# Attention head pairs moved from 64-row matmuls to zero-padded 128-row matmuls, with matching limits on early buffer allocation in the scheduler

A Trainium2 kernel in Tile, reviewed for correctness before it was run.

## The reference

~~~python
import jax, jax.numpy as jnp
from jax import lax
import numpy as np
D_MODEL = 1024
BATCH = 1
SEQ = 512
DEPTH = 2
N_MEM = 256
EPS = 1e-6
A_WIDTH = D_MODEL // 2
A_CONV = 3
B_HEADS = 8
B_HEAD_DIM = D_MODEL // (2 * B_HEADS)
DILATED_PATTERN = ((128, 1), (512, 4), (2048, 16))
C_HEADS = 8
C_HEAD_DIM = D_MODEL // C_HEADS
C_CONV = 4
C_CHUNK = 64
X_HEADS = 4
X_HEAD_DIM = 64
D_FF = 2816
N_EXPERTS = 8
TOP_K = 2
D_FF_EXPERT = D_FF // 2
N_EVEN = (DEPTH + 1) // 2
N_ODD = DEPTH // 2
kernel_name = 'hybrid_conv_dilated_deltanet_moe_block'
def rms_norm(x, g):
    xf = x.astype(jnp.float32)
    y = xf * lax.rsqrt(jnp.mean(xf * xf, axis=-1, keepdims=True) + EPS)
    return (y * g.astype(jnp.float32)).astype(x.dtype)
def l2_norm(x):
    xf = x.astype(jnp.float32)
    return xf * lax.rsqrt(jnp.sum(xf * xf, axis=-1, keepdims=True) + EPS)
def causal_dwconv(x, w):
    k = w.shape[0]
    return lax.conv_general_dilated(x, w[:, None, :], window_strides=(1,), padding=[(k - 1, 0)],
                                    dimension_numbers=('NWC', 'WIO', 'NWC'),
                                    feature_group_count=x.shape[-1])
def banded_attention(q, k, v, w):
    n, L, h, hd = q.shape
    nb = -(-L // w)
    pad = nb * w - L
    q = jnp.pad(q, ((0, 0), (0, pad), (0, 0), (0, 0))).reshape(n, nb, w, h, hd)
    k = jnp.pad(k, ((0, 0), (w, pad), (0, 0), (0, 0))).reshape(n, nb + 1, w, h, hd)
    v = jnp.pad(v, ((0, 0), (w, pad), (0, 0), (0, 0))).reshape(n, nb + 1, w, h, hd)
    k2 = jnp.concatenate([k[:, :-1], k[:, 1:]], axis=2)
    v2 = jnp.concatenate([v[:, :-1], v[:, 1:]], axis=2)
    s = jnp.einsum('nbqhd,nbkhd->nbhqk', q, k2).astype(jnp.float32) * (hd ** -0.5)
    qi = jnp.arange(w)[:, None]
    kj = jnp.arange(2 * w)[None, :]
    dist = qi + w - kj
    kpos = jnp.arange(nb)[:, None, None] * w + kj[None] - w
    valid = (dist >= 0) & (dist <= w) & (kpos >= 0)
    s = jnp.where(valid[None, :, None], s, -jnp.inf)
    m = jnp.max(s, axis=-1, keepdims=True)
    p = jnp.exp(s - m)
    den = jnp.sum(p, axis=-1)
    o = jnp.einsum('nbhqk,nbkhd->nbqhd', p, v2.astype(jnp.float32))
    o = o / jnp.moveaxis(den, 2, 3)[..., None]
    lse = m[..., 0] + jnp.log(den)
    o = o.reshape(n, nb * w, h, hd)[:, :L]
    lse = jnp.moveaxis(lse, 2, 3).reshape(n, nb * w, h)[:, :L]
    return o, lse
def dilated_attention(q, k, v):
    b, s, h, hd = q.shape
    outs, lses = [], []
    for window, d in DILATED_PATTERN:
        L = s // d
        def to_sub(t):
            return t.reshape(b, L, d, h, hd).transpose(0, 2, 1, 3, 4).reshape(b * d, L, h, hd)
        o, lse = banded_attention(to_sub(q), to_sub(k), to_sub(v), window // d)
        outs.append(o.reshape(b, d, L, h, hd).transpose(0, 2, 1, 3, 4).reshape(b, s, h, hd))
        lses.append(lse.reshape(b, d, L, h).transpose(0, 2, 1, 3).reshape(b, s, h))
    wts = jax.nn.softmax(jnp.stack(lses), axis=0)
    return jnp.einsum('gbsh,gbshd->bshd', wts, jnp.stack(outs))
def conv_dilated_mixer(u, w_in, conv_w, q_g, k_g, w_out):
    b, s, _ = u.shape
    gb, gc, xc, q, k, v = jnp.split(u @ w_in, 6, axis=-1)
    a = gb * causal_dwconv(gc * xc, conv_w)
    q = rms_norm(q.reshape(b, s, B_HEADS, B_HEAD_DIM), q_g)
    k = rms_norm(k.reshape(b, s, B_HEADS, B_HEAD_DIM), k_g)
    v = v.reshape(b, s, B_HEADS, B_HEAD_DIM)
    o = dilated_attention(q, k, v).astype(u.dtype).reshape(b, s, B_HEADS * B_HEAD_DIM)
    return jnp.concatenate([a, o], axis=-1) @ w_out
def gated_delta_rule(q, k, v, beta, g):
    b, s, h, dk = q.shape
    dv = v.shape[-1]
    nc = s // C_CHUNK
    def chunk(t):
        t = t.astype(jnp.float32).reshape((b, nc, C_CHUNK) + t.shape[2:])
        return jnp.moveaxis(t, 3, 2)
    q = chunk(l2_norm(q)) * (dk ** -0.5)
    k = chunk(l2_norm(k))
    v = chunk(v)
    beta = chunk(beta)
    gc = jnp.cumsum(chunk(g), axis=-1)
    causal = jnp.tril(jnp.ones((C_CHUNK, C_CHUNK), dtype=bool))
    strict = jnp.tril(jnp.ones((C_CHUNK, C_CHUNK), dtype=bool), -1)
    decay = jnp.exp(jnp.where(causal, gc[..., :, None] - gc[..., None, :], -jnp.inf))
    kk = jnp.einsum('bnhid,bnhjd->bnhij', k, k)
    a_mat = jnp.where(strict, beta[..., :, None] * kk * decay, 0.0) + jnp.eye(C_CHUNK, dtype=jnp.float32)
    u = lax.linalg.triangular_solve(a_mat, v * beta[..., None], left_side=True, lower=True, unit_diagonal=True)
    w = lax.linalg.triangular_solve(a_mat, k * (beta * jnp.exp(gc))[..., None], left_side=True, lower=True,
                                    unit_diagonal=True)
    attn = jnp.einsum('bnhid,bnhjd->bnhij', q, k) * decay
    q_dec = q * jnp.exp(gc)[..., None]
    k_dec = k * jnp.exp(gc[..., -1:] - gc)[..., None]
    g_last = jnp.exp(gc[..., -1])
    def step(state, inp):
        qd, kd, uc, wc, at, gl = inp
        v_new = uc - jnp.einsum('bhcd,bhde->bhce', wc, state)
        o = jnp.einsum('bhcd,bhde->bhce', qd, state) + jnp.einsum('bhij,bhje->bhie', at, v_new)
        state = state * gl[..., None, None] + jnp.einsum('bhcd,bhce->bhde', kd, v_new)
        return state, o
    xs = (jnp.moveaxis(q_dec, 1, 0), jnp.moveaxis(k_dec, 1, 0), jnp.moveaxis(u, 1, 0),
          jnp.moveaxis(w, 1, 0), jnp.moveaxis(attn, 1, 0), jnp.moveaxis(g_last, 1, 0))
    state0 = jnp.zeros((b, h, dk, dv), jnp.float32)
    _, o = lax.scan(step, state0, xs)
    return jnp.moveaxis(jnp.moveaxis(o, 0, 1), 2, 3).reshape(b, s, h, dv)
def deltanet_mixer(u, w_in, conv_w, a_log, dt_bias, o_g, w_out):
    b, s, _ = u.shape
    proj = u @ w_in
    qkv, gate, bb, aa = jnp.split(proj, [3 * D_MODEL, 4 * D_MODEL, 4 * D_MODEL + C_HEADS], axis=-1)
    qkv = jax.nn.silu(causal_dwconv(qkv, conv_w))
    q, k, v = [t.reshape(b, s, C_HEADS, C_HEAD_DIM) for t in jnp.split(qkv, 3, axis=-1)]
    beta = jax.nn.sigmoid(bb.astype(jnp.float32))
    g = -jnp.exp(a_log.astype(jnp.float32)) * jax.nn.softplus(aa.astype(jnp.float32) + dt_bias.astype(jnp.float32))
    o = gated_delta_rule(q, k, v, beta, g)
    o = rms_norm(o, o_g).astype(u.dtype) * jax.nn.silu(gate.reshape(b, s, C_HEADS, C_HEAD_DIM))
    return o.reshape(b, s, C_HEADS * C_HEAD_DIM) @ w_out
def memory_cross_attention(u, mem_n, w_q, w_kv, q_g, k_g, w_o):
    b, s, _ = u.shape
    m = mem_n.shape[1]
    q = rms_norm((u @ w_q).reshape(b, s, X_HEADS, X_HEAD_DIM), q_g)
    k, v = jnp.split(mem_n @ w_kv, 2, axis=-1)
    k = rms_norm(k.reshape(b, m, X_HEADS, X_HEAD_DIM), k_g)
    v = v.reshape(b, m, X_HEADS, X_HEAD_DIM)
    sc = jnp.einsum('bshd,bmhd->bhsm', q, k).astype(jnp.float32) * (X_HEAD_DIM ** -0.5)
    p = jax.nn.softmax(sc, axis=-1).astype(v.dtype)
    o = jnp.einsum('bhsm,bmhd->bshd', p, v).reshape(b, s, X_HEADS * X_HEAD_DIM)
    return o @ w_o
def swiglu(u, w_gu, w_down):
    gt, up = jnp.split(u @ w_gu, 2, axis=-1)
    return (jax.nn.silu(gt) * up) @ w_down
def moe_swiglu(u, router, w_gu, w_down):
    logits = (u @ router).astype(jnp.float32)
    top_val, top_idx = lax.top_k(logits, TOP_K)
    top_w = jax.nn.softmax(top_val, axis=-1)
    combine = jnp.sum(jax.nn.one_hot(top_idx, N_EXPERTS, dtype=jnp.float32) * top_w[..., None], axis=-2)
    y = jnp.zeros_like(u)
    for e in range(N_EXPERTS):
        y = y + combine[..., e:e + 1].astype(u.dtype) * swiglu(u, w_gu[e], w_down[e])
    return y
def setup_inputs(seed: int = 0) -> dict:
    key = jax.random.key(seed)
    ks = iter(jax.random.split(key, 40))
    def nrm(shape, scale):
        return jax.random.normal(next(ks), shape, jnp.float32) * scale
    def gain(shape):
        return 1.0 + 0.02 * jax.random.normal(next(ks), shape, jnp.float32)
    d = D_MODEL
    dt = jnp.exp(jax.random.uniform(next(ks), (N_ODD, C_HEADS), jnp.float32, np.log(1e-3), np.log(1e-1)))
    return {
        'x': nrm((BATCH, SEQ, d), 1.0),
        'mem': nrm((BATCH, N_MEM, d), 1.0),
        'norm_mix': gain((DEPTH, d)),
        'norm_xattn': gain((DEPTH, d)),
        'norm_mem': gain((DEPTH, d)),
        'norm_ffn': gain((DEPTH, d)),
        'ev_w_in': nrm((N_EVEN, d, 3 * A_WIDTH + 3 * B_HEADS * B_HEAD_DIM), d ** -0.5),
        'ev_conv': nrm((N_EVEN, A_CONV, A_WIDTH), A_CONV ** -0.5),
        'ev_q_norm': gain((N_EVEN, B_HEAD_DIM)),
        'ev_k_norm': gain((N_EVEN, B_HEAD_DIM)),
        'ev_w_out': nrm((N_EVEN, A_WIDTH + B_HEADS * B_HEAD_DIM, d), (A_WIDTH + B_HEADS * B_HEAD_DIM) ** -0.5),
        'od_w_in': nrm((N_ODD, d, 4 * C_HEADS * C_HEAD_DIM + 2 * C_HEADS), d ** -0.5),
        'od_conv': nrm((N_ODD, C_CONV, 3 * C_HEADS * C_HEAD_DIM), C_CONV ** -0.5),
        'od_a_log': jnp.log(jax.random.uniform(next(ks), (N_ODD, C_HEADS), jnp.float32, 1.0, 16.0)),
        'od_dt_bias': jnp.log(jnp.expm1(dt)),
        'od_o_norm': gain((N_ODD, C_HEAD_DIM)),
        'od_w_out': nrm((N_ODD, C_HEADS * C_HEAD_DIM, d), (C_HEADS * C_HEAD_DIM) ** -0.5),
        'xa_w_q': nrm((DEPTH, d, X_HEADS * X_HEAD_DIM), d ** -0.5),
        'xa_w_kv': nrm((DEPTH, d, 2 * X_HEADS * X_HEAD_DIM), d ** -0.5),
        'xa_q_norm': gain((DEPTH, X_HEAD_DIM)),
        'xa_k_norm': gain((DEPTH, X_HEAD_DIM)),
        'xa_w_o': nrm((DEPTH, X_HEADS * X_HEAD_DIM, d), (X_HEADS * X_HEAD_DIM) ** -0.5),
        'ff_w_gu': nrm((N_EVEN, d, 2 * D_FF), d ** -0.5),
        'ff_w_down': nrm((N_EVEN, D_FF, d), D_FF ** -0.5),
        'moe_router': nrm((N_ODD, d, N_EXPERTS), d ** -0.5),
        'moe_w_gu': nrm((N_ODD, N_EXPERTS, d, 2 * D_FF_EXPERT), d ** -0.5),
        'moe_w_down': nrm((N_ODD, N_EXPERTS, D_FF_EXPERT, d), D_FF_EXPERT ** -0.5),
    }
def reference(x, mem, norm_mix, norm_xattn, norm_mem, norm_ffn,
              ev_w_in, ev_conv, ev_q_norm, ev_k_norm, ev_w_out,
              od_w_in, od_conv, od_a_log, od_dt_bias, od_o_norm, od_w_out,
              xa_w_q, xa_w_kv, xa_q_norm, xa_k_norm, xa_w_o,
              ff_w_gu, ff_w_down, moe_router, moe_w_gu, moe_w_down):
    h = x
    for layer in range(DEPTH):
        i = layer // 2
        u = rms_norm(h, norm_mix[layer])
        if layer % 2 == 0:
            h = h + conv_dilated_mixer(u, ev_w_in[i], ev_conv[i], ev_q_norm[i], ev_k_norm[i], ev_w_out[i])
        else:
            h = h + deltanet_mixer(u, od_w_in[i], od_conv[i], od_a_log[i], od_dt_bias[i], od_o_norm[i], od_w_out[i])
        h = h + memory_cross_attention(rms_norm(h, norm_xattn[layer]), rms_norm(mem, norm_mem[layer]),
                                       xa_w_q[layer], xa_w_kv[layer], xa_q_norm[layer], xa_k_norm[layer],
                                       xa_w_o[layer])
        u = rms_norm(h, norm_ffn[layer])
        if layer % 2 == 0:
            h = h + swiglu(u, ff_w_gu[i], ff_w_down[i])
        else:
            h = h + moe_swiglu(u, moe_router[i], moe_w_gu[i], moe_w_down[i])
    return h
_drawn_inputs = setup_inputs
def setup_inputs(seed=0):
    import zlib
    import numpy as np
    out = dict(_drawn_inputs(seed))
    spreads = {}
    factors = {'norm_xattn': 5.409,
     'norm_mem': 3.091,
     'ev_q_norm': 3.533,
     'ev_k_norm': 4.976,
     'xa_q_norm': 4.47,
     'xa_k_norm': 3.021,
     'norm_ffn': 2.899,
     'od_o_norm': 4.646}
    for name, (base, spread) in spreads.items():
        noise = np.random.default_rng([zlib.crc32(name.encode()), seed]).standard_normal(out[name].shape)
        drawn = base * np.exp(spread * noise) if base else spread * noise
        out[name] = __import__('jax').numpy.asarray(drawn.astype(out[name].dtype))
    for name, factor in factors.items():
        out[name] = (out[name] * factor).astype(out[name].dtype)
    return out
~~~

## The kernel before

This version passed the check below.

Parts that the change does not touch are left out, as marked.

~~~python
import bisect
import heapq
from contextlib import ExitStack
import numpy as np
import concourse.bacc
import concourse.bass as bass
import concourse.tile as tile
from concourse import bass_utils, mybir
from concourse._compat import with_exitstack
F32 = mybir.dt.float32
F32R = mybir.dt.float32r
I32 = mybir.dt.int32
U32 = mybir.dt.uint32
AF = mybir.ActivationFunctionType
ALU = mybir.AluOpType
AX = mybir.AxisListType
PSUM = bass.MemoryType.PSUM
DRAM = bass.MemoryType.DRAM
P = 128
S = 512
D = 1024
NT = 4
KD = 8
EPS = 1e-6
MEMN = 256
HB, HDB = 8, 64
HX = 4
HC = 8
FJ = 22
HF = FJ // 2
NE = 8
EJ = 11
CAPS = (160, 168, 152, 144, 136, 128, 128, 128)
TURN = (0, 5, 1, 6, 2, 3, 4, 7)
CMAX = max(P, *CAPS)
CAP = CAPS[0]
ROWS = S + CMAX
SL = S + 192
KEY0 = float(1 << 20)
NEG = -1.0e30
# ... lines 41 to 46 left out
class Arena:
    def __init__(self, units):
        self.units, self.used, self.at = units, [False] * units, [-1.0] * units
    def find(self, n):
        best = None
        for u in range(0, self.units - n + 1, n):
# ... lines 53 to 58 left out
            key = (-near, max(self.at[u:u + n]))
            if best is None or key < best[0]:
                best = key, u
        return None if best is None else best[1]
# ... lines 63 to 65 left out
            self.used[u:u + n] = [True] * n
        return u
    def free(self, u, n, now):
        self.used[u:u + n] = [False] * n
        self.at[u:u + n] = [now] * n
class Queue:
    ENG = ("pe", "act", "dve", "pool", "sp")
    LAT = {("act", "dve"): 140.0, ("dve", "pe"): 250.0, ("pe", "act"): 200.0, ("act", "pe"): 290.0,
           ("pe", "dve"): 200.0, ("dve", "act"): 130.0, ("pool", "dve"): 60.0, ("dve", "dve"): 127.0,
           ("act", "act"): 200.0, ("pe", "pe"): 3.0}
    DMALAT = 850.0
    TICK = 10240.0 / 3
    TUNE = ((1.2, 2000, 8, 0), (1.5, 500, 2, 1), (0.5, 2000, 0, 0), (1.5, 500, 2, 1), (1.5, 500, 2, 1), (0.3, 500, 4, 2), (1.5, 500, 2, 1))
    def __init__(self, tc, plan=None):
        self.tc, nc, self.plan = tc, tc.nc, plan
        self.slots, self.orders = {}, []
        self.real = {"pe": nc.tensor, "act": nc.scalar, "dve": nc.vector, "pool": nc.gpsimd, "sp": nc.sync}
        for e in self.ENG:
            setattr(self, e, _Engine(self, e))
        self.ops = []
        self.tiles = {}
        self.names = set()
        self.hist = {}
        self.marks = []
        self.base = None
    def tile(self, pool, cls, cap, shape, dtype, name, group=None, gcap=None):
        assert name not in self.names
        self.names.add(name)
        if self.plan is not None and cls == "m":
            return self.view(name, shape, dtype, self.plan[0][name])
        size = 1
        tag = cls if self.plan is None or cap == 1 else f"{cls}_{self.plan[0][name]}"
        if cls == "m":
            n = int(np.prod(shape[1:]))
            size = 1 if n <= 512 else 2 if n <= 1024 else 4
            tag = f"m{size}"
        t = pool.tile(shape, dtype, tag=tag, name=name, bufs=cap if tag == cls else 1)
        self.tiles[t.tensor.name] = {"cls": (cls, cap), "grp": (group, gcap) if group else None, "name": name, "size": size}
        return t
    def view(self, name, shape, dtype, u):
        n = int(np.prod(shape[1:]))
        nc = self.tc.nc
        if self.base is None:
            self.base = nc.bump_sbuf(UNITS * 2048)
        t = nc.alloc_sbuf_tensor_at("m_" + name, [P, n], dtype, offset=self.base[0] + u * 2048)
        v = t.ap()[:shape[0]]
        if len(shape) > 2:
            ax = "abcd"[:len(shape) - 1]
            v = v.rearrange(f"p ({' '.join(ax)}) -> p {' '.join(ax)}", **dict(zip(ax[:-1], shape[1:-1])))
        return v
    @staticmethod
    def _region(ap):
        name = ap.tensor.name
        if ap.space in (PSUM, DRAM):
            return name, None
        dims = [(int(s), int(n)) for s, n in ap.ap]
        off = int(ap.offset)
        pst, pn = dims[0]
        base = off % pst if pst else off
        p0 = off // pst if pst else 0
        segs = [(base, base + 1)]
        for st, n in reversed(dims[1:]):
            if st == 0 or n == 1:
                continue
            if len(segs) == 1 and segs[0][1] - segs[0][0] >= st:
                segs = [(segs[0][0], segs[0][1] + st * (n - 1))]
            elif len(segs) * n <= 32:
# ... lines 133 to 137 left out
    def _overlap(a, b):
        if a is None or b is None:
            return True
        if a[0] >= b[1] or b[0] >= a[1]:
            return False
        return any(x0 < y1 and y0 < x1 for x0, x1 in a[2] for y0, y1 in b[2])
    def record(self, eng, meth, args, kw):
        if self.plan is not None:
            kw.pop("behind", None)
            self.ops.append({"eng": eng, "meth": meth, "args": args, "kw": kw})
            return len(self.ops) - 1
        outs, ins = [], []
        behind = kw.pop("behind", None)
        deps = set()
        for i, v in enumerate(args):
            if isinstance(v, Later):
                deps.add(v.after)
                v = v.like
            if isinstance(v, bass.AP):
                (outs if i == 0 else ins).append(v)
        for k, v in kw.items():
            if isinstance(v, bass.IndirectOffsetOnAxis):
                ins.append(v.ap)
            elif isinstance(v, bass.AP):
                (outs if k in ("out", "accum_out") else ins).append(v)
        i = len(self.ops)
# ... lines 164 to 188 left out
    @staticmethod
    def _free(ap):
        n = 1
        for _, c in list(ap.ap)[1:]:
            n *= int(c)
        return n
    def _cost(self, eng, meth, args, kw, outs, ins):
        if meth == "load_index":
            return (500.0, 0.0)
# ... lines 198 to 236 left out
        return 100 + 2.4 * n
    def _pe_run(self, now, cols, rows, load):
        left, frac = max(cols, load), cols / max(cols, load)
        t = now
# ... lines 241 to 255 left out
    def flush(self):
        ops = self.ops
        N = len(ops)
        if self.plan is None:
            self._schedule(ops)
        else:
            before = {}
            for i in self.plan[1].pop(0):
# ... lines 264 to 269 left out
                if o["eng"] in before:
                    self.tc.add_manual_dep(r.ins, before[o["eng"]], mybir.DependencyInfo(
# ... lines 272 to 277 left out
    def _schedule(self, ops):
        N = len(ops)
        part = [bisect.bisect_right(self.marks, i) for i in range(N)]
        tune = lambda i: self.TUNE[part[i]]
        first, last = {}, {}
        for i, o in enumerate(ops):
            for t in o["tiles"]:
                first.setdefault(t, i)
# ... lines 286 to 292 left out
        nuse = {t: 0 for t in first}
        for o in ops:
            for t in o["tiles"]:
                nuse[t] += 1
        users, next_ = [[] for _ in range(N)], [[] for _ in range(N)]
        nd = [0] * N
        for i, o in enumerate(ops):
            nd[i] = len(o["deps"])
            for j in o["deps"]:
# ... lines 302 to 305 left out
        due, t = [0.0] * N, 0.0
        for i, o in enumerate(ops):
            if o["eng"] == "pe":
                t += max(o["cost"][2], o["cost"][0]) / 2.4
            due[i] = t
        for i in range(N - 1, -1, -1):
            o = ops[i]
            c = o["cost"]
            if o["eng"] == "pe":
# ... lines 315 to 317 left out
            for j in o["deps"]:
                lat = self.DMALAT if "dma" in ops[j]["meth"] else self.LAT.get((ops[j]["eng"], o["eng"]), 160.0)
                due[j] = min(due[j], due[i] - tune(i)[0] * (c + lat))
            o["prio"] = due[i]
        live = {k: 0 for k in caps}
        pool_free = {k: [(-1.0, n) for n in range(v)] for k, v in caps.items() if k != "m"}
        arena = Arena(UNITS)
        size = lambda k, t: self.tiles[t]["size"] if k == "m" else 1
        alloc = set()
        head = {k: 0 for k in caps}
        ready = {e: [] for e in self.ENG}
        fut = []
        rt = [0.0] * N
        done = [False] * N
        frontier = 0
        free_t = {e: 0.0 for e in self.ENG}
        dma_free = 0.0
        act_tab = None
        self.pe_tick, self.pe_cols, self.pe_fast = 0, 0.0, False
        seq = []
        reading = {}
# ... lines 339 to 348 left out
        def fits(i, k, ts_):
            room = caps[k] - live[k] - sum(size(k, t) for t in ts_)
            if room < 0:
                return False
            if k == "m":
                got = [(arena.take(size(k, t)), size(k, t)) for t in ts_]
                for u, n in got:
                    if u is not None:
                        arena.used[u:u + n] = [False] * n
                if any(u is None for u, _ in got):
                    return False
            q, h = order[k], head[k]
            while h < len(q) and q[h] in alloc:
                h += 1
            head[k] = h
            if all(qpos[k][t] < h + len(ts_) for t in ts_):
                return True
            if room < (16 if k == "s" else tune(i)[2] if k == "m" else tune(i)[3] if k == "ps" else 0):
                return False
            top = max(qpos[k][t] for t in ts_)
            end = first[q[top]]
            c = 0
            ev = []
            for t in livet[k]:
                c += size(k, t)
                if last[t] < end:
                    ev.append((max(last[t], frontier) + 1, -size(k, t)))
            for n in range(h, top + 1):
                t = q[n]
                if t in ts_:
                    c += size(k, t)
                    if last[t] < end:
                        ev.append((max(last[t], frontier) + 1, -size(k, t)))
                elif t not in alloc:
                    ev.append((first[t], size(k, t)))
# ... lines 384 to 386 left out
            if c > caps[k]:
                return False
            for _, d in ev:
                c += d
                if c > caps[k]:
                    return False
            return True
        def feasible(i):
            if i in failed:
                k, v = failed[i]
                if ver[k] == v:
                    return False
            need = {}
            for t in ops[i]["tiles"]:
                if t not in alloc:
                    for k in keys(t):
                        need.setdefault(k, []).append(t)
            for k, ts_ in need.items():
                if not fits(i, k, ts_):
                    failed[i] = (k, ver[k])
                    return False
            return True
        remaining = N
        evq = []
        now = 0.0
        TAB = {AF.Exp: "exp", AF.Ln: "ln", AF.Silu: "silu"}
        pend = []
        while remaining:
            while fut and fut[0][0] <= now:
                _, _, i = heapq.heappop(fut)
                heapq.heappush(ready[ops[i]["eng"]], (ops[i]["prio"], i))
            while evq and evq[0][0] <= now:
                _, t = heapq.heappop(evq)
                ck, u = self.tiles[t]["cls"][0], self.slots[self.tiles[t]["name"]]
# ... lines 421 to 424 left out
                for k in keys(t):
                    livet[k].discard(t)
                    live[k] -= size(k, t)
                    ver[k] += 1
            progress = False
            for e in sorted(self.ENG, key=lambda e: ready[e][0] if ready[e] else (float("inf"), 0)):
                if free_t[e] > now or not ready[e]:
                    continue
                q = ready[e]
                skipped, pick, alt = [], None, None
                tries = 1 if e == "sp" else 32
                while q and len(skipped) < tries:
                    p, i = heapq.heappop(q)
                    if not feasible(i):
                        skipped.append((p, i))
                        continue
                    wait = max([reading[b][e == "act"] for b in ops[i]["banks"] if b in reading], default=0.0)
                    if wait > now:
                        heapq.heappush(fut, (wait, len(seq), i))
                        continue
                    tb = TAB.get(ops[i]["args"][2]) if e == "act" else None
                    if tb and act_tab and tb != act_tab and now - rt[i] < tune(i)[1]:
                        alt = alt or (p, i)
                        skipped.append((p, i))
                        continue
# ... lines 450 to 479 left out
                else:
                    if e == "act":
                        tb = TAB.get(o["args"][2])
                        if tb and tb != act_tab:
                            c += 1283.0
                            act_tab = tb
# ... lines 486 to 493 left out
                remaining -= 1
                while frontier < N and done[frontier]:
                    frontier += 1
                for t in o["tiles"]:
                    nuse[t] -= 1
                    if nuse[t] == 0:
                        heapq.heappush(evq, (fin + (60.0 if "dma" not in o["meth"] else 3000.0 if e == "pool" else 1200.0), t))
                for j in next_[i]:
                    nd[j] -= 1
# ... lines 503 to 505 left out
                for j in users[i]:
                    nd[j] -= 1
                    f2 = fin + (self.DMALAT if "dma" in o["meth"] else self.LAT.get((e, ops[j]["eng"]), 160.0))
                    rt[j] = max(rt[j], f2)
                    if nd[j] == 0:
# ... lines 511 to 513 left out
            nxt = [x for x in (fut[0][0] if fut else None, evq[0][0] if evq else None) if x is not None]
            nxt += [f for e, f in free_t.items() if f > now and ready[e]]
            nxt = [x for x in nxt if x > now]
            assert nxt, "the schedule is stuck"
            now = min(nxt)
        self.orders.append(seq)
class _Engine:
    def __init__(self, q, eng):
        self._q, self._e = q, eng
    def __getattr__(self, meth):
        return lambda *args, **kw: self._q.record(self._e, meth, args, kw)
UNITS, NS, NRAW, NW = 87, 56, 5, 10
@with_exitstack
def trunk_kernel(ctx: ExitStack, tc: tile.TileContext, a, out, plan=None):
    nc = tc.nc
    Q = Queue(tc, plan)
    V, A, T, G, SP = Q.dve, Q.act, Q.pe, Q.pool, Q.sp
    cst = ctx.enter_context(tc.tile_pool(name="cst", bufs=1))
    sb = ctx.enter_context(tc.tile_pool(name="sb", bufs=1))
    pp = ctx.enter_context(tc.tile_pool(name="pp", bufs=8, space=PSUM))
    dp = ctx.enter_context(tc.tile_pool(name="dp", bufs=1, space=DRAM))
    def bank(name):
        return Q.tile(pp, "ps", 8, [P, 512], F32, name)
    def u8(name, shape=(P, 4, 512), dtype=F32, group=None, gcap=None):
        return Q.tile(sb, "m", UNITS, list(shape), dtype, name, group, gcap)
    def u4(name, shape=(P, D), dtype=F32, group=None, gcap=None):
        return u8(name, shape, dtype, group, gcap)
    def u2(name, shape=(P, 512), dtype=F32):
        return u8(name, shape, dtype)
    def sm(name, shape, dtype=F32):
        return Q.tile(sb, "s", NS, list(shape), dtype, name)
    def fixed(name, shape, dtype=F32):
        return Q.tile(cst, name, 1, list(shape), dtype, name)
    def const(name, shape, src):
        t = fixed(name, shape)
        SP.dma_start(t, src)
        return t
    def bcast(src, n):
        return bass.AP(tensor=src.tensor, offset=src.offset, ap=[[0, P], [1, n]])
    h = [fixed(f"h{t}", [P, D]) for t in range(NT)]
    SP.dma_start(h[0], a["x"][:P, :])
    ident = fixed("ident", [P, P])
    mhalf = fixed("mhalf", [P, 1])
    G.memset(mhalf, -0.5)
    def split(hi, lo, src):
        A.activation(hi, src, AF.Copy)
        V.tensor_tensor(lo, src, hi.bitcast(F32), op=ALU.subtract)
    def scaled_split(hi, lo, src, f):
        A.activation(hi, src, AF.Copy, scale=f)
        V.scalar_tensor_tensor(lo, src, f, hi.bitcast(F32), op0=ALU.mult, op1=ALU.subtract)
    def unit(src, shape, name):
        shape = [P] + list(shape)
        r = u4(f"{name}_r", shape, F32, "raw", NRAW)
        SP.dma_start(r, src)
        hi = u4(f"{name}_h", shape, F32R, "w", NW)
        lo = u4(f"{name}_l", shape, F32R, "w", NW)
        split(hi, lo, r)
        return hi, lo
    def mm3(ps, ah, al, bh, bl, first, last):
        T.matmul(ps, ah, bh, start=first, stop=False)
        T.matmul(ps, ah, bl, start=False, stop=False)
        T.matmul(ps, al, bh, start=False, stop=last)
    def rstd(ss, width, n, name):
        m = sm(f"{name}_m", [P, n])
# ... lines 578 to 580 left out
        return r
    def gain(src, name):
        g = u4(name)
        SP.dma_start(g, bcast(src, D))
        return g
    def normed(x, g, name):
        xn = u4(f"{name}_xn")
        ss = sm(f"{name}_ss", [P, 1])
        A.activation(xn, x, AF.Square, accum_out=ss)
# ... lines 590 to 592 left out
    def scaled(x, g, name):
        xg, jk = u4(f"{name}_xg"), u4(f"{name}_jk")
        V.tensor_tensor(xg, x, g, op=ALU.mult)
        ss = sm(f"{name}_ss", [P, 1])
        A.activation(jk, x, AF.Square, accum_out=ss)
        return xg, rstd(ss, D, 1, name)
    def transposed(xn, dst, name):
        for q in range(2):
            ps = bank(f"{name}_tp{q}")
            for k in range(4):
                T.transpose(ps[:, k * P:(k + 1) * P], xn[:, (4 * q + k) * P:(4 * q + k + 1) * P], ident)
            hi, lo = dst(q)
            split(hi, lo, ps.rearrange("p (k c) -> p k c", k=4))
    def new_xT(name):
        return [[u8(f"{name}{n}{q}", dtype=F32R) for q in range(2)] for n in "hl"]
    def norm_T(t, g, xT, name):
        xn = normed(h[t], g, f"{name}{t}")
        sl = slice(t * P, (t + 1) * P)
        transposed(xn, lambda q: (xT[0][q][:, :, sl], xT[1][q][:, :, sl]), f"{name}{t}")
        return xn
    def head_norm(ps, nh, name, pre=None):
# ... lines 614 to 626 left out
    def ts_proj(xT, sl, units, cols, name):
        ps = bank(name)
        kk = 0
        for hi, lo in units:
            for k in range(hi.shape[1]):
                q, r = divmod(kk, 4)
                mm3(ps[:, :cols], xT[0][q][:, r, sl], xT[1][q][:, r, sl], hi[:, k], lo[:, k], kk == 0, kk == KD - 1)
                kk += 1
        return ps
    def ws_proj(xT, src, name, toks=slice(0, S), parts=1):
        u = unit(src, (KD, P), f"{name}w")
        n = (toks.stop - toks.start) // parts
        ps = bank(name)[:, :n * parts]
        for i in range(parts):
            tk = slice(toks.start + i * n, toks.start + (i + 1) * n)
            for k in range(KD):
                q, r = divmod(k, 4)
                mm3(ps[:, i * n:(i + 1) * n], u[0][:, k], u[1][:, k], xT[0][q][:, r, tk], xT[1][q][:, r, tk], k == 0, k == KD - 1)
        return ps
    def resid(t, n, ps):
        sl = slice(n * 512, (n + 1) * 512)
        V.tensor_tensor(h[t][:, sl], h[t][:, sl], ps, op=ALU.add)
    tsl = lambda t: slice(t * P, (t + 1) * P)
    memK, memV, gqx = {}, {}, {}
    def mem_kv(l):
        g = gain(a["norm_mem"][l], f"gmem{l}")
        mT = [[u8(f"mT{l}{n}{q}", (P, 4, MEMN), F32R) for q in range(2)] for n in "hl"]
        for m in range(2):
            mt = u4(f"mt{l}_{m}")
            SP.dma_start(mt, a["mem"][m * P:(m + 1) * P, :])
            xn = normed(mt, g, f"mem{l}_{m}")
            transposed(xn, lambda q: (mT[0][q][:, :, tsl(m)], mT[1][q][:, :, tsl(m)]), f"mem{l}_{m}")
        us = [unit(a["xa_w_kv"][l, :, 2 * i:2 * i + 2, :], (2, 512), f"wkv{l}_{i}") for i in range(4)]
        kT = [u2(f"memK{l}{n}", (P, 2, MEMN), F32R) for n in "hl"]
        vv = u2(f"memV{l}", (P, 2, MEMN))
        gq = const(f"gqx{l}", [P, 1], a["xa_q_norm2"][l])
        gk = const(f"gkx{l}", [P, 1], a["xa_k_norm2"][l])
        V.tensor_scalar(gq, gq, 0.125, None, op0=ALU.mult)
        for m in range(2):
            ps = ts_proj(mT, tsl(m), us, 512, f"kv{l}_{m}")
            A.activation(vv[:, m, :], ps[:, 256:512], AF.Copy)
            y = head_norm(ps[:, :256], HX, f"mk{l}_{m}")
            pt = bank(f"mkt{l}_{m}")
            for pr in range(2):
                T.transpose(pt[:, tsl(pr)], y[:, tsl(pr)], ident)
            scaled_split(kT[0][:, :, tsl(m)], kT[1][:, :, tsl(m)], pt[:, :256].rearrange("p (a b) -> p a b", a=2), gk)
        memK[l], memV[l], gqx[l] = kT, vv, gq
    def xattn_prep(l):
        g = gain(a["norm_xattn"][l], f"gxa{l}")
        res = []
        for nm, shape, src in (("wxq", (2, 4, 256), lambda i: a["xa_w_q"][l, :, 4 * i:4 * i + 4, :]),
                               ("wxo", (2, D), lambda i: a["xa_w_o"][l, i * P:(i + 1) * P, :])):
            hi, lo = (u8(f"{nm}{l}{n}", (P,) + shape, F32R) for n in "hl")
            for i in range(2):
                r = u4(f"{nm}{l}_{i}_r", (P,) + shape[1:], F32, "raw", NRAW)
                SP.dma_start(r, src(i))
                split(hi[:, i], lo[:, i], r)
            res.append([(hi[:, i], lo[:, i]) for i in range(2)])
        return [g] + res
    def xattn_tile(l, t, prep):
        g, wq, wo = prep
        xn, rq = scaled(h[t], g, f"xa{l}_{t}")
        x2 = [[u2(f"xaT{l}_{t}{n}{q}", (P, 4, P), F32R) for q in range(2)] for n in "hl"]
        transposed(xn, lambda q: (x2[0][q], x2[1][q]), f"xa{l}_{t}")
        ps = ts_proj(x2, slice(0, P), wq, 256, f"xaq{l}_{t}")
        y = head_norm(ps[:, :256], HX, f"xq{l}_{t}", rq)
        pt = bank(f"xqt{l}_{t}")
        for pr in range(2):
            T.transpose(pt[:, tsl(pr)], y[:, tsl(pr)], ident)
        qT = [u2(f"xqT{l}_{t}{n}", (P, 2, P), F32R) for n in "hl"]
        scaled_split(qT[0], qT[1], pt[:, :256].rearrange("p (a b) -> p a b", a=2), gqx[l])
        tps = [bank(f"xpt{l}_{t}_{m}") for m in range(2)]
        scs = [bank(f"xsc{l}_{t}_{s}") for s in range(2)]
        for pr in range(2):
            for s in range(2):
                rows = slice(64 * s, 64 * s + 64)
                mm3(scs[s][:, pr * 256:(pr + 1) * 256], qT[0][rows, pr], qT[1][rows, pr], memK[l][0][rows, pr], memK[l][1][rows, pr], True, True)
        for s in range(2):
            sc = scs[s]
            nm = sm(f"xnm{l}_{t}_{s}", [P, 2])
            dn = sm(f"xdn{l}_{t}_{s}", [P, 2])
            V.tensor_reduce(nm, sc.rearrange("p (a b) -> p a b", a=2), axis=AX.X, op=ALU.max)
            V.tensor_scalar(nm, nm, -1.0, None, op0=ALU.mult)
            e = u2(f"xe{l}_{t}_{s}", (P, 2, 256))
            for pr in range(2):
                A.activation(e[:, pr], sc[:, pr * 256:(pr + 1) * 256], AF.Exp, bias=nm[:, pr:pr + 1], scale=1.0, accum_out=dn[:, pr:pr + 1])
            V.reciprocal(dn, dn)
            V.tensor_tensor(e, e, dn.unsqueeze(2).to_broadcast([P, 2, 256]), op=ALU.mult)
            for pr in range(2):
                for m in range(2):
                    T.transpose(tps[m][:, tsl(2 * pr + s)], e[:, pr, tsl(m)], ident)
        pT = [u2(f"xpT{l}_{t}_{m}", (P, HX, P)) for m in range(2)]
        A.activation(pT[0], tps[0].rearrange("p (a b) -> p a b", a=HX), AF.Copy)
        V.tensor_copy(pT[1], tps[1].rearrange("p (a b) -> p a b", a=HX))
        po = bank(f"xpo{l}_{t}")
        for pr in range(2):
            for m in range(2):
                for s in range(2):
                    hh = 2 * pr + s
                    T.matmul(po[64 * s:64 * s + 64, tsl(pr)], memV[l][:, m, hh * 64:hh * 64 + 64], pT[m][:, hh, :],
                             start=(m == 0), stop=(m == 1))
        oh = u2(f"xoh{l}_{t}", (P, 2, P), F32R)
        ol = u2(f"xol{l}_{t}", (P, 2, P), F32R)
        split(oh, ol, po[:, :256].rearrange("p (a b) -> p a b", a=2))
        for n in range(2):
            ps = bank(f"xo{l}_{t}_{n}")
            for pr in range(2):
                sl = slice(n * 512, n * 512 + 512)
                mm3(ps, oh[:, pr], ol[:, pr], wo[pr][0][:, sl], wo[pr][1][:, sl], pr == 0, pr == 1)
            resid(t, n, ps)
    class OutProj:
        def __init__(self, w, cat, name):
            self.w, self.cat, self.name, self.loads = w, cat, name, 0
        def load(self, n):
            self.loads += 1
            return [unit(self.w[n, :, 2 * i:2 * i + 2, :], (2, 512), f"{self.name}{self.loads}_{i}") for i in range(4)]
        def tile(self, n, t, us):
            resid(t, n, ts_proj(self.cat, tsl(t), us, 512, f"{self.name}p{n}_{t}"))
    xT = new_xT("xT0")
    g0 = gain(a["norm_mix"][0], "gmix0")
    at = SP.dma_start(ident, a["c_ident"])
    for t in range(1, NT):
        SP.dma_start(h[t], a["x"][t * P:(t + 1) * P, :], behind=at)
    cmask = u2("cmask")
    SP.dma_start(cmask, a["c_mask"])
    gq = const("gqe", [P, 1], a["ev_q_norm2"])
    gk = const("gke", [P, 1], a["ev_k_norm2"])
    cw = const("cwe", [P, 4, 3], a["ev_conv_t"])
    V.tensor_scalar(gq, gq, 0.125, None, op0=ALU.mult)
    for t in range(NT):
        norm_T(t, g0, xT, "n0_")
    qT, kT = ([u8(f"{nm}Te{n}", dtype=F32R) for n in "hl"] for nm in "qk")
    vt = []
    for gi, nm in enumerate(("q", "k", "v")):
        us = []
        for i in range(4):
            src = a["ev_w_in"][2 * i * P:(2 * i + 2) * P, 1536 + gi * 512:1536 + (gi + 1) * 512]
            us.append(unit(src.rearrange("(k p) c -> p k c", p=P), (2, 512), f"we{nm}{i}"))
        for t in range(NT):
            ps = ts_proj(xT, tsl(t), us, 512, f"ep{nm}{t}")
            if nm == "v":
                v = u2(f"ve{t}")
                A.activation(v, ps, AF.Copy)
                vt.append(v)
                continue
            y = head_norm(ps, HB, f"e{nm}{t}")
            pt = bank(f"et{nm}{t}")
            for pr in range(4):
                T.transpose(pt[:, tsl(pr)], y[:, tsl(pr)], ident)
            dst, gg = (qT, gq) if nm == "q" else (kT, gk)
            scaled_split(dst[0][:, :, tsl(t)], dst[1][:, :, tsl(t)], pt.rearrange("p (a b) -> p a b", a=4), gg)
    cat = new_xT("cat")
    def attn_pair(tp, pr):
        po = bank(f"epo{tp}_{pr}")
        for t in (2 * tp, 2 * tp + 1):
            n = (t + 1) * P
            pss = [bank(f"es{2 * pr + s}_{t}") for s in range(2)]
            for s in range(2):
                rows = slice(64 * s, 64 * s + 64)
                mm3(pss[s][:, :n], qT[0][rows, pr, tsl(t)], qT[1][rows, pr, tsl(t)], kT[0][rows, pr, :n], kT[1][rows, pr, :n], True, True)
            PT = []
            for s in range(2):
                hh = 2 * pr + s
                ps = pss[s]
                sc = u2(f"esc{hh}_{t}")
                mx = sm(f"emx{hh}_{t}", [P, 1])
                dn = sm(f"edn{hh}_{t}", [P, 1])
                V.tensor_tensor(sc[:, :n], ps[:, :n], cmask[:, 512 - n:], op=ALU.add)
                V.tensor_reduce(mx, sc[:, :n], axis=AX.X, op=ALU.max, negate=True)
                A.activation(sc[:, :n], sc[:, :n], AF.Exp, bias=mx, scale=1.0, accum_out=dn)
                V.reciprocal(dn, dn)
                V.tensor_scalar(sc[:, :n], sc[:, :n], dn, None, op0=ALU.mult)
                pt = bank(f"ept{hh}_{t}")
                for j in range(t + 1):
                    T.transpose(pt[:, tsl(j)], sc[:, tsl(j)], ident)
                PT.append(u2(f"ePT{hh}_{t}"))
                A.activation(PT[s][:, :n], pt[:, :n], AF.Copy)
            for j in range(t + 1):
                for s in range(2):
                    hh = 2 * pr + s
                    T.matmul(po[64 * s:64 * s + 64, tsl(t % 2)], vt[j][:, hh * 64:hh * 64 + 64], PT[s][:, tsl(j)], start=(j == 0), stop=(j == t))
        cs = slice(256 * tp, 256 * tp + 256)
        split(cat[0][1][:, pr, cs], cat[1][1][:, pr, cs], po[:, :256])
    def conv_tile(i):
        pgc = ws_proj(xT, a["ev_w_a"][4 + i], f"pag{i}")
        z = u2(f"az{i}")
        A.activation(z, pgc, AF.Copy)
        pxc = ws_proj(xT, a["ev_w_a"][8 + i], f"pax{i}")
        V.tensor_tensor(z, z, pxc, op=ALU.mult)
        y = u2(f"ay{i}")
        A.activation(y, z, AF.Copy, scale=cw[:, i, 2:3])
        for w in (1, 0):
            d = 2 - w
            V.scalar_tensor_tensor(y[:, d:], z[:, :S - d], cw[:, i, w:w + 1], y[:, d:], op0=ALU.mult, op1=ALU.add)
# ... lines 821 to 829 left out
    op.tile(0, 0, w0)
    attn_pair(1, 1)
    op.tile(0, 1, w0)
    w1 = op.load(1)
    attn_pair(1, 2)
    op.tile(1, 0, w1)
    attn_pair(1, 3)
    op.tile(1, 1, w1)
# ... lines 838 to 842 left out
    for t in (2, 3):
        op.tile(1, t, w1)
    w0 = op.load(0)
    for t in (2, 3):
        op.tile(0, t, w0)
# ... lines 848 to 854 left out
    EARLY = 4
    HALVES = (slice(0, 256), slice(256, 512))
    def gate_up(hf, j, hid, toks, nm=""):
        n = toks.stop - toks.start
        pg = ws_proj(xT, a["ff_w_gu"][hf * HF + j], f"pg{hf}_{j}{nm}", toks)
        sg = u2(f"fsg{hf}_{j}{nm}")[:, :n]
        A.activation(sg, pg, AF.Silu)
        pu = ws_proj(xT, a["ff_w_gu"][FJ + hf * HF + j], f"pu{hf}_{j}{nm}", toks)
        V.tensor_tensor(sg, sg, pu, op=ALU.mult)
        split(hid[0][j // 4][:, j % 4, toks], hid[1][j // 4][:, j % 4, toks], sg)
    for hf in range(2):
        hid = [[u8(f"hid{hf}{n}{q}", dtype=F32R) for q in range(3)] for n in "hl"]
        early = 0 if hf else EARLY
        for j in range(early):
# ... lines 869 to 874 left out
        for j in range(early, HF):
            gate_up(hf, j, hid, slice(0, S))
        us = {}
        def down(j, t, n, ps):
            hi, lo = us[j]
            nn = slice(n * 512, (n + 1) * 512)
            mm3(ps, hid[0][j // 4][:, j % 4, tsl(t)], hid[1][j // 4][:, j % 4, tsl(t)], hi[:, nn], lo[:, nn], j == 0, j == HF - 1)
        acc = {(t, n): bank(f"fd{hf}_{t}_{n}") for t in range(NT) for n in range(2)}
        W = NW // 2
# ... lines 884 to 902 left out
    tri_d = [[dp.tile([NT * 8 * PITCH16], F32, name=f"tri{i}_{j}") for j in range(3)] for i in range(3)]
# ... lines 904 to 962 left out
    r512 = lambda x: x.rearrange("p (a b) -> p a b", a=NT)
    def conv_silu(ps, j, name, dst):
        y = u2(f"{name}_cy")
        A.activation(y, ps, AF.Copy, scale=cwo[:, j, 3:4])
# ... lines 967 to 970 left out
        return y
    def tok_major(src, name):
        ps = bank(name)
        for t in range(NT):
            T.transpose(ps[:, tsl(t)], src[:, tsl(t)], ident)
        return ps
    def l2_scale(src, jk, name):
        ss = sm(f"{name}_ss", [P, 4])
        for t in range(NT):
# ... lines 980 to 985 left out
    def invert16(LT, hd):
# ... lines 987 to 990 left out
        N, Y = wk[:, 0:256], wk[:, 256:320]
        tmp = wk[:, 512:1024]
        X, XT = xb[:, 0:256], xb[:, 256:512]
# ... lines 994 to 1024 left out
    for hd in range(HC):
# ... lines 1026 to 1042 left out
        DT = u2(f"DT{hd}", (P, NT, P))
# ... lines 1044 to 1048 left out
        LT = u2(f"LT{hd}", (P, NT, P))
# ... lines 1050 to 1060 left out
        X, TX = invert16(LT, hd)
        def tr4(src, dst, name):
            ps = bank(name)
            for t in range(NT):
# ... lines 1065 to 1069 left out
        Y = u2(f"Y{hd}_0", (P, NT, P))
# ... lines 1071 to 1082 left out
        Y = u2(f"Y{hd}_1", (P, NT, 32))
# ... lines 1084 to 1094 left out
        Y = u2(f"Y{hd}_2", (P, NT, 64))
# ... lines 1096 to 1160 left out
    for n, w in ((0, w0), (1, w1)):
        for t in (0, 1):
            op.tile(n, t, w)
    for t in (0, 1):
        xattn_tile(1, t, prep)
    for t in (2, 3):
        op.tile(1, t, w1)
    w0 = op.load(0)
    for t in (2, 3):
        op.tile(0, t, w0)
    for t in (2, 3):
        xattn_tile(1, t, prep)
    xnd = dp.tile([ROWS, D], F32, name="xnd")
    tab = dp.tile([NE * SL, 2], F32, name="tab")
# ... lines 1175 to 1195 left out
    PK = [(0, 0), (0, 1), (0, 2), (1, 0), (2, 0), (2, 1), (2, 2), (1, 1)]
# ... lines 1197 to 1299 left out
    def slots(at, cap):
        return tab[at, :].rearrange("(c p) v -> p c v", p=chunks(cap)[1])
    def gather(pfx, rows, cap, xe=None):
        nch, CH = chunks(cap)
        tk = sm(f"{pfx}tk", [CH, nch, 2])
# ... lines 1305 to 1324 left out
    JS = ((0, 4), (4, 8), (8, EJ))
# ... lines 1326 to 1356 left out
    def columns_out(pfx, w_gu, w_down, tok, cap):
        tk, idx, xe = tok
        nch, CH = chunks(cap)
        def prod(ps, wh, wl, x, first, last):
            T.matmul(ps[:, :2 * cap], wh, x, start=first, stop=False)
            T.matmul(ps[:, :cap], wl, x[:, 0], start=False, stop=last)
        def combine(ps, dst, name):
            hf = u2(name, (P, cap))
            A.activation(hf, ps[:, cap:2 * cap], AF.Copy)
# ... lines 1366 to 1435 left out
def _layout(inputs):
# ... lines 1437 to 1450 left out
    r["ev_q_norm2"] = c(np.tile(f["ev_q_norm"][0], 2)[:, None])
    r["ev_k_norm2"] = c(np.tile(f["ev_k_norm"][0], 2)[:, None])
# ... lines 1453 to 1463 left out
    r["xa_q_norm2"] = c(np.tile(f["xa_q_norm"], (1, 2))[:, :, None])
    r["xa_k_norm2"] = c(np.tile(f["xa_k_norm"], (1, 2))[:, :, None])
# ... lines 1466 to 1473 left out
def _constants():
# ... lines 1475 to 1485 left out
    r["c_eye16"] = np.tile(np.eye(16, dtype=np.float32), (32, 1, 1))
# ... lines 1487 to 1489 left out
    r["c_iota8"] = np.tile(np.arange(8, dtype=np.float32), (P, 1))
    r["c_iocap"] = np.tile(np.arange(CAP, dtype=np.float32), (P, 1))
# ... lines 1492 to 1495 left out
    r["c_key"] = np.tile(np.stack([key, 8 * caps + 7.5 + first, caps]), (P, 1, 1))
# ... lines 1497 to 1501 left out
def _program(shapes, plan):
    nc = concourse.bacc.Bacc("TRN2", target_bir_lowering=False, num_devices=1)
    aps = {n: nc.dram_tensor(f"in_{n}_dram", s, mybir.dt.from_np(np.dtype(d)), kind="ExternalInput").ap()
           for n, (s, d) in shapes.items()}
    out = nc.dram_tensor("out_0_dram", (ROWS, D), F32, kind="ExternalOutput").ap()
# ... lines 1507 to 1521 left out
~~~

## The change

The two attention blocks used to multiply each head on its own 64 partitions, and to write each head's output to its own 64 PSUM partitions. The change makes every such matmul use the full 128×128 array. Queries get a per-head gain column that is zero on the other head's half, and values sit in 128-column blocks whose other half is zeroed, so both heads of a pair accumulate into one PSUM group. Because the zeroing memsets depend on nothing, the list scheduler is told not to allocate their slots out of order, nor slots for work more than `AHEAD` operations past the frontier.

~~~diff
--- before.py
+++ after.py
@@ -74,8 +74,9 @@
            ("pe", "dve"): 200.0, ("dve", "act"): 130.0, ("pool", "dve"): 60.0, ("dve", "dve"): 127.0,
            ("act", "act"): 200.0, ("pe", "pe"): 3.0}
     DMALAT = 850.0
     TICK = 10240.0 / 3
+    AHEAD = 2000
     TUNE = ((1.2, 2000, 8, 0), (1.5, 500, 2, 1), (0.5, 2000, 0, 0), (1.5, 500, 2, 1), (1.5, 500, 2, 1), (0.3, 500, 4, 2), (1.5, 500, 2, 1))
     def __init__(self, tc, plan=None):
         self.tc, nc, self.plan = tc, tc.nc, plan
         self.slots, self.orders = {}, []
@@ -362,8 +363,10 @@
                 h += 1
             head[k] = h
             if all(qpos[k][t] < h + len(ts_) for t in ts_):
                 return True
+            if k == "m" and (ops[i]["meth"] == "memset" or i > frontier + self.AHEAD):
+                return False
             if room < (16 if k == "s" else tune(i)[2] if k == "m" else tune(i)[3] if k == "ps" else 0):
                 return False
             top = max(qpos[k][t] for t in ts_)
             end = first[q[top]]
@@ -560,8 +563,17 @@
         V.tensor_tensor(lo, src, hi.bitcast(F32), op=ALU.subtract)
     def scaled_split(hi, lo, src, f):
         A.activation(hi, src, AF.Copy, scale=f)
         V.scalar_tensor_tensor(lo, src, f, hi.bitcast(F32), op0=ALU.mult, op1=ALU.subtract)
+    def halves(g, name):
+        z = fixed(name, [P, 2])
+        G.memset(z, 0.0)
+        for s in range(2):
+            V.tensor_scalar(z[64 * s:64 * s + 64, s:s + 1], g[64 * s:64 * s + 64], 0.125, None, op0=ALU.mult)
+        return z
+    def padded(hi, lo, src, gz):
+        for s in range(2):
+            scaled_split(hi(s), lo(s), src, gz[:, s:s + 1])
     def unit(src, shape, name):
         shape = [P] + list(shape)
         r = u4(f"{name}_r", shape, F32, "raw", NRAW)
         SP.dma_start(r, src)
@@ -646,8 +658,10 @@
     def resid(t, n, ps):
         sl = slice(n * 512, (n + 1) * 512)
         V.tensor_tensor(h[t][:, sl], h[t][:, sl], ps, op=ALU.add)
     tsl = lambda t: slice(t * P, (t + 1) * P)
+    def own_half(v, n):
+        return bass.AP(tensor=v.tensor, offset=v.offset, ap=[list(v.ap[0]), [256, n], [192, 2], [1, 64]])
     memK, memV, gqx = {}, {}, {}
     def mem_kv(l):
         g = gain(a["norm_mem"][l], f"gmem{l}")
         mT = [[u8(f"mT{l}{n}{q}", (P, 4, MEMN), F32R) for q in range(2)] for n in "hl"]
@@ -657,15 +671,15 @@
             xn = normed(mt, g, f"mem{l}_{m}")
             transposed(xn, lambda q: (mT[0][q][:, :, tsl(m)], mT[1][q][:, :, tsl(m)]), f"mem{l}_{m}")
         us = [unit(a["xa_w_kv"][l, :, 2 * i:2 * i + 2, :], (2, 512), f"wkv{l}_{i}") for i in range(4)]
         kT = [u2(f"memK{l}{n}", (P, 2, MEMN), F32R) for n in "hl"]
-        vv = u2(f"memV{l}", (P, 2, MEMN))
-        gq = const(f"gqx{l}", [P, 1], a["xa_q_norm2"][l])
+        vv = u4(f"memV{l}", (P, 2, HX, P))
+        G.memset(vv, 0.0)
+        gq = halves(const(f"gqx{l}", [P, 1], a["xa_q_norm2"][l]), f"gqz{l}")
         gk = const(f"gkx{l}", [P, 1], a["xa_k_norm2"][l])
-        V.tensor_scalar(gq, gq, 0.125, None, op0=ALU.mult)
         for m in range(2):
             ps = ts_proj(mT, tsl(m), us, 512, f"kv{l}_{m}")
-            A.activation(vv[:, m, :], ps[:, 256:512], AF.Copy)
+            A.activation(own_half(vv[:, m], 2), ps[:, 256:512].rearrange("p (a s c) -> p a s c", a=2, s=2), AF.Copy)
             y = head_norm(ps[:, :256], HX, f"mk{l}_{m}")
             pt = bank(f"mkt{l}_{m}")
             for pr in range(2):
                 T.transpose(pt[:, tsl(pr)], y[:, tsl(pr)], ident)
@@ -692,16 +706,15 @@
         y = head_norm(ps[:, :256], HX, f"xq{l}_{t}", rq)
         pt = bank(f"xqt{l}_{t}")
         for pr in range(2):
             T.transpose(pt[:, tsl(pr)], y[:, tsl(pr)], ident)
-        qT = [u2(f"xqT{l}_{t}{n}", (P, 2, P), F32R) for n in "hl"]
-        scaled_split(qT[0], qT[1], pt[:, :256].rearrange("p (a b) -> p a b", a=2), gqx[l])
+        qT = [u2(f"xqT{l}_{t}{n}", (P, 2, 2, P), F32R) for n in "hl"]
+        padded(lambda s: qT[0][:, s], lambda s: qT[1][:, s], pt[:, :256].rearrange("p (a b) -> p a b", a=2), gqx[l])
         tps = [bank(f"xpt{l}_{t}_{m}") for m in range(2)]
         scs = [bank(f"xsc{l}_{t}_{s}") for s in range(2)]
         for pr in range(2):
             for s in range(2):
-                rows = slice(64 * s, 64 * s + 64)
-                mm3(scs[s][:, pr * 256:(pr + 1) * 256], qT[0][rows, pr], qT[1][rows, pr], memK[l][0][rows, pr], memK[l][1][rows, pr], True, True)
+                mm3(scs[s][:, pr * 256:(pr + 1) * 256], qT[0][:, s, pr], qT[1][:, s, pr], memK[l][0][:, pr], memK[l][1][:, pr], True, True)
         for s in range(2):
             sc = scs[s]
             nm = sm(f"xnm{l}_{t}_{s}", [P, 2])
             dn = sm(f"xdn{l}_{t}_{s}", [P, 2])
@@ -722,10 +735,9 @@
         for pr in range(2):
             for m in range(2):
                 for s in range(2):
                     hh = 2 * pr + s
-                    T.matmul(po[64 * s:64 * s + 64, tsl(pr)], memV[l][:, m, hh * 64:hh * 64 + 64], pT[m][:, hh, :],
-                             start=(m == 0), stop=(m == 1))
+                    T.matmul(po[:, tsl(pr)], memV[l][:, m, hh], pT[m][:, hh, :], start=(m == 0 and s == 0), stop=(m == 1 and s == 1))
         oh = u2(f"xoh{l}_{t}", (P, 2, P), F32R)
         ol = u2(f"xol{l}_{t}", (P, 2, P), F32R)
         split(oh, ol, po[:, :256].rearrange("p (a b) -> p a b", a=2))
         for n in range(2):
@@ -748,15 +760,15 @@
     for t in range(1, NT):
         SP.dma_start(h[t], a["x"][t * P:(t + 1) * P, :], behind=at)
     cmask = u2("cmask")
     SP.dma_start(cmask, a["c_mask"])
-    gq = const("gqe", [P, 1], a["ev_q_norm2"])
+    gqz = halves(const("gqe", [P, 1], a["ev_q_norm2"]), "gqez")
     gk = const("gke", [P, 1], a["ev_k_norm2"])
     cw = const("cwe", [P, 4, 3], a["ev_conv_t"])
-    V.tensor_scalar(gq, gq, 0.125, None, op0=ALU.mult)
     for t in range(NT):
         norm_T(t, g0, xT, "n0_")
-    qT, kT = ([u8(f"{nm}Te{n}", dtype=F32R) for n in "hl"] for nm in "qk")
+    qT = u8("qTe")
+    kT = [u8(f"kTe{n}", dtype=F32R) for n in "hl"]
     vt = []
     for gi, nm in enumerate(("q", "k", "v")):
         us = []
         for i in range(4):
@@ -764,27 +776,33 @@
             us.append(unit(src.rearrange("(k p) c -> p k c", p=P), (2, 512), f"we{nm}{i}"))
         for t in range(NT):
             ps = ts_proj(xT, tsl(t), us, 512, f"ep{nm}{t}")
             if nm == "v":
-                v = u2(f"ve{t}")
-                A.activation(v, ps, AF.Copy)
+                v = u4(f"ve{t}", (P, HB, P))
+                G.memset(v, 0.0)
+                A.activation(own_half(v, 4), ps.rearrange("p (a s c) -> p a s c", a=4, s=2), AF.Copy)
                 vt.append(v)
                 continue
             y = head_norm(ps, HB, f"e{nm}{t}")
             pt = bank(f"et{nm}{t}")
             for pr in range(4):
                 T.transpose(pt[:, tsl(pr)], y[:, tsl(pr)], ident)
-            dst, gg = (qT, gq) if nm == "q" else (kT, gk)
-            scaled_split(dst[0][:, :, tsl(t)], dst[1][:, :, tsl(t)], pt.rearrange("p (a b) -> p a b", a=4), gg)
+            pt = pt.rearrange("p (a b) -> p a b", a=4)
+            if nm == "q":
+                A.activation(qT[:, :, tsl(t)], pt, AF.Copy)
+            else:
+                scaled_split(kT[0][:, :, tsl(t)], kT[1][:, :, tsl(t)], pt, gk)
     cat = new_xT("cat")
     def attn_pair(tp, pr):
         po = bank(f"epo{tp}_{pr}")
+        cs = slice(256 * tp, 256 * tp + 256)
+        qz = [u2(f"eqz{tp}_{pr}{n}", (P, 2, 256), F32R) for n in "hl"]
+        padded(lambda s: qz[0][:, s], lambda s: qz[1][:, s], qT[:, pr, cs], gqz)
         for t in (2 * tp, 2 * tp + 1):
             n = (t + 1) * P
             pss = [bank(f"es{2 * pr + s}_{t}") for s in range(2)]
             for s in range(2):
-                rows = slice(64 * s, 64 * s + 64)
-                mm3(pss[s][:, :n], qT[0][rows, pr, tsl(t)], qT[1][rows, pr, tsl(t)], kT[0][rows, pr, :n], kT[1][rows, pr, :n], True, True)
+                mm3(pss[s][:, :n], qz[0][:, s, tsl(t % 2)], qz[1][:, s, tsl(t % 2)], kT[0][:, pr, :n], kT[1][:, pr, :n], True, True)
             PT = []
             for s in range(2):
                 hh = 2 * pr + s
                 ps = pss[s]
@@ -803,10 +821,9 @@
                 A.activation(PT[s][:, :n], pt[:, :n], AF.Copy)
             for j in range(t + 1):
                 for s in range(2):
                     hh = 2 * pr + s
-                    T.matmul(po[64 * s:64 * s + 64, tsl(t % 2)], vt[j][:, hh * 64:hh * 64 + 64], PT[s][:, tsl(j)], start=(j == 0), stop=(j == t))
-        cs = slice(256 * tp, 256 * tp + 256)
+                    T.matmul(po[:, tsl(t % 2)], vt[j][:, hh], PT[s][:, tsl(j)], start=(j == 0 and s == 0), stop=(j == t and s == 1))
         split(cat[0][1][:, pr, cs], cat[1][1][:, pr, cs], po[:, :256])
     def conv_tile(i):
         pgc = ws_proj(xT, a["ev_w_a"][4 + i], f"pag{i}")
         z = u2(f"az{i}")
~~~

## The check

The check is the build for the chip, then a run in the instruction-level simulator with its race detector on. The run must end, and the outputs must be finite and agree with the reference within bounds. The ways it can end:

A. it passes
B. a data race: two accesses to the same memory (SBUF, PSUM or DRAM) that nothing orders, a PSUM bank conflict among them
C. a semaphore race: a wait that different increments can meet, or an increment or clear that is not ordered with a wait and can change what the wait sees
D. deadlock or hang: instructions wait on each other for ever, whether the build finds the cycle, the simulator stops, or the run times out
E. NaN or inf turns up in an output or on the way
F. wrong values: finite, but they differ from the reference by more than the check allows
G. a read of memory that was never written or still holds another tile's data, or an access out of bounds
H. the build refuses the kernel: no space, an operand or instruction that the hardware rules do not allow, or a check of the builder such as low-precision accumulation
I. the chip stops the program with an error

## The review, before the run

**Value layout.** `own_half` uses steps `[256, n], [192, 2], [1, 64]`. Head hh = 2a+s belongs at 128·hh + 64·s = 256a + 192s, which matches. The largest index is 3·256+192+63 = 1023 for `ve{t}` (1024 elements) and 256+192+63 = 511 for `vv[:, m]` (512 elements), so both stay in bounds. The source `"p (a s c) -> p a s c"` has the same shape, with three free dimensions. Both tiles are zeroed first by `G.memset(v, 0.0)` or `G.memset(vv, 0.0)`, so every column the matmul loads has been written.

**Order of memset, copy and matmul.** Pool writes the whole tile, ACT overwrites half of it, and PE reads everything. The ACT write overlaps the memset and waits for it. PE overlaps ACT's segments, so the chain is ordered even if only the last writer is remembered. In the custom `_region`, the strided write becomes 8 segments, under the limit of 32, and each `vt[j][:, hh]` read meets its own segment.

**Query padding.** `halves` zeroes `z` and then writes `z[0:64, 0]` and `z[64:128, 1]` as 0.125·gain. The old in-place 0.125 scaling is removed, so the factor applies once. `padded` fills both s blocks of hi and lo, and the masked half becomes 0·src − 0 = 0 for finite src. The `kT` and `memK` halves that meet those zeros are finite and fully written, so no NaN leaks through.

**Indices.** `qz` is (P, 2, 256) and is read with `tsl(t % 2)`, which is relative to `cs = 256*tp`. `xqT` is (P, s, pr, P), is filled through `[:, s]` and is read through `[:, s, pr]`. `qTe` is now plain F32 and is read only by `padded`. Matmul operands keep matched types: F32R with F32R for the scores, F32 with F32 for the values.

**PSUM groups.** In `po[:, tsl(t % 2)]` the start is at j=0, s=0 and the stop at j=t, s=1. In the cross attention the start is at m=0, s=0 and the stop at m=1, s=1. Only one group is open at a time, and `_region` treats a PSUM tensor as one whole, so program order holds within the bank. The second column block's start clears the bank's bits only after the first block has finished, and leaves its data alone, as the Trainium skill's PSUM page describes.

**Numerics.** The padding adds exact zeros, and the hi/lo products are the same. Routing in the later MoE layer should see at most rounding-order noise.

**Arena.** `qTe` goes from 8 units to 4. The four `ve` tiles go from 4 units to 8. Each `memV` goes from 1 to 2, and each pair adds two one-unit `eqz` tiles. `xqT` grows to 512 elements and still takes one unit. A rough live set during even attention is xT 16, qT 4, kT 8, cat 16, ve 8 and mask 1, plus memory tiles and temporaries. That leaves room for weights under 87 units.

**Scheduler gate: the place that deserves the least trust.** The new `return False` sits after the in-order test `all(qpos[k][t] < h + len(ts_) ...)`, so a tile at the head of the order is never refused by it. The `failed` cache is keyed on `ver`. A frontier move alone does not refresh it, but the in-order path and the room both depend on allocations and frees; frees visibly raise `ver`, and the elided allocation code presumably does too. Six new memsets on arena tiles stay well under Pool's 32 tries. The remaining danger is SP, with `tries = 1`. A far-ahead load at the top of its heap could block a needed nearer one and trip "the schedule is stuck". That requires a priority inversion across 2000 operations, which is unlikely.

**Space.** Three more `[P, 2]` constants cost some tens of bytes per partition. The remaining margin cannot be seen, because much of the allocation is left out.

**Names.** `gqz{l}`, `gqez` and `eqz{tp}_{pr}{n}` are unique, so the name assert holds.

Chances: A 0.80, B 0.03, C 0.01, D 0.04, E 0.01, F 0.03, G 0.02, H 0.05, I 0.01.

Forecast: A

## The result

The version passed the check. It also gave the right result on a Trainium2 chip.

## Which parts matter

Each of these was run through the same check:

- the change without its part at lines 78 to 366 (from `TUNE = ((1.2, 2000, 8, 0), (1.5, 500, 2, 1), (0.5, 2000, 0, 0), (1.5, `) of the kernel before: passed the check
- the change without its part at lines 781 to 808 (from `for t in (2 * tp, 2 * tp + 1):`) of the kernel before: was refused by the build ("IndexError: too many indices for AP: access pattern is 2-dimensional, but 3 were indexed /   line 1528, in build: _program(shapes, None) /   line 1524, in _program: trunk_kernel(tc, aps, out, plan)")

## Why

The version passed the simulator check and gave the right result on a chip. What follows is why each risky place holds, mostly by reading. The two runs with a part left out settle only what is said of them here.

**One PSUM group for two heads.** Both heads now write all 128 partitions of the same columns: `T.matmul(po[:, tsl(t % 2)], vt[j][:, hh], PT[s][:, tsl(j)], start=(j == 0 and s == 0), stop=(j == t and s == 1))`. Each head's block of `vt[j]` is zero in the columns of its partner, so each matmul adds zero to the partner's partitions. By the Trainium skill's PSUM page, a starting matmul overwrites what it addresses and later ones add. Had `start=(j == 0)` been kept, the second head's first matmul would have put zeros over the first head's partial sum. On a chip that would be finite, wrong output (not run).

The group also needs its first matmul to stay first. `_region` returns `name, None` for PSUM and `_overlap` then returns `True`, so accesses to one bank count as touching. The lines of `record` that turn this into dependencies are left out above.

**Zeroed value blocks.** `G.memset(v, 0.0)` writes all 1024 columns, and the ACT copy through `own_half` then fills half of them. Head 2a+s belongs at 128(2a+s) + 64s = 256a + 192s, which are the steps `[256, n], [192, 2], [1, 64]`. The last index is 3·256+192+63 = 1023. With 128 in place of 192, an odd head would land in its partner's half of the output (not run). Without the memset, PE would load columns that this tile never wrote (not run).

**Padded queries.** `halves` zeroes a `[P, 2]` tile and puts 0.125·gain in rows 0–63 of column 0 and rows 64–127 of column 1. `padded` writes both blocks in full, the idle half being 0·src − 0. The key tiles are fully written and finite, so the longer contraction adds exact zeros. The old in-place scaling by 0.125 is gone, so the factor is applied once. Keeping it as well would have made the factor on the scores 1/64 instead of 1/8 (not run).

**Parts that must move together.** `qT` became one plain `u8("qTe")` tile instead of a hi/lo list. With the part from `for t in (2 * tp, 2 * tp + 1):` left out, the build refused the kernel: "too many indices for AP: access pattern is 2-dimensional, but 3 were indexed". The old line `qT[0][rows, pr, tsl(t)]` takes `[0]` of an access pattern, which drops the partition dimension and leaves two to be indexed by three. The trace shows `_program(shapes, None)`, the build without a plan.

**Scheduler gate.** Without `AHEAD` and its `return False`, the kernel still passed. The gate is therefore not what keeps this version correct or free of a stuck schedule. The full version passed too, so the gate did not jam the schedule there: it stands after the test `all(qpos[k][t] < h + len(ts_) for t in ts_)`, so tiles next in order that have room are admitted before it is reached.

**Not settled.** Neither run shows whether the gate shortens the schedule, or how many of the 87 units are free at the peak. No run leaves out the memsets, the single start or the gain halves on their own.

## On a chip

A simulator pass alone would leave open whether physical PSUM accumulates the merged groups the same way and whether the real engines keep the modelled order. Here the result states that the version also gave the right values on a Trainium2 chip, so neither spoiled the values of that run, though right values do not by themselves show that the order was kept. Nothing shown speaks to speed.

## The review in hindsight

The forecast of A was right. The deciding steps were worked with numbers: the block offset "256a + 192s", the check that the factor 0.125 "applies once", and the reading that in each merged group "Only one group is open at a time". These are the places where a slip would have given wrong values on a chip, and each was closed by a line of code.

The place named for least trust, the scheduler gate, turned out not to matter for correctness: the kernel passed with the gate and without it. The review's reason for not fearing it, that an in-order tile "is never refused by it", is sound for the test itself. Its remark on the `failed` cache was a fair reservation, because the lines that would show whether an allocation raises `ver` are left out.

One small gap is real. The review says the second column block, a group of its own, starts only after the first has finished, but it does not spell out that the single start makes the order of the two heads matter, where previously each half carried its own start. The conclusion it drew from `_region` covers that case all the same.

## What to carry to other kernels

When head pairs are merged into one PSUM accumulation group, check that only the first matmul of the whole group starts it, because a second start overwrites what the first head left. Check that the padding is written everywhere the matmul reads, and work the strided block offsets out to the last element. When a tile changes from a hi/lo list to a single tile, follow every reader: here, with the readers in `attn_pair` left unchanged, the build refused the kernel.
